# Weight ring cut from 60 to 52 blocks, with operands split into smaller pieces and handed back in parts as their products finish

A Trainium2 kernel in Tile, reviewed for correctness before it was run.

## The reference

~~~python
import jax, jax.numpy as jnp
from jax import lax
import numpy as np
D_MODEL = 4096
BATCH = 1
SEQ = 256
DEPTH = 1
N_BRANCHES = 2
POOL_WIDTH = D_MODEL // 2
CONV_WIDTH = D_MODEL // 2
POOL_WINDOWS = (2, 4, 8, 16)
N_POOL_GROUPS = len(POOL_WINDOWS)
POOL_GROUP_DIM = POOL_WIDTH // N_POOL_GROUPS
CONV_K = 3
NORM_EPS = 1e-6
SPLIT_SIZES = (POOL_WIDTH, POOL_WIDTH, CONV_WIDTH, CONV_WIDTH, CONV_WIDTH, CONV_WIDTH,
               N_BRANCHES * D_MODEL)
PROJ_WIDTH = sum(SPLIT_SIZES)
SPLIT_POINTS = tuple(int(v) for v in np.cumsum(SPLIT_SIZES)[:-1])
kernel_name = "hybrid_pool_shortconv_gated_merge"
def rmsnorm(x, w):
    xf = x.astype(jnp.float32)
    y = xf * lax.rsqrt(jnp.mean(xf * xf, axis=-1, keepdims=True) + NORM_EPS)
    return (y * w.astype(jnp.float32)).astype(x.dtype)
def causal_multiscale_pool(u, pool_w, pool_scale):
    b, s, _ = u.shape
    ug = u.reshape(b, s, N_POOL_GROUPS, POOL_GROUP_DIM).astype(jnp.float32)
    cs = lax.cumsum(ug, axis=1)
    cs_pad = jnp.concatenate([jnp.zeros((b, 1, N_POOL_GROUPS, POOL_GROUP_DIM), jnp.float32), cs], axis=1)
    t1 = jnp.arange(1, s + 1, dtype=jnp.float32)
    pooled = []
    for g, w in enumerate(POOL_WINDOWS):
        upper = cs_pad[:, 1:, g]
        lower = jnp.concatenate([jnp.zeros((b, w - 1, POOL_GROUP_DIM), jnp.float32),
                                 cs_pad[:, : s + 1 - w, g]], axis=1)
        count = jnp.minimum(t1, jnp.float32(w))[None, :, None]
        pooled.append((upper - lower) / count - ug[:, :, g])
    pooled = jnp.stack(pooled, axis=2).astype(u.dtype)
    mixed = jnp.einsum('bsgc,gcd->bsgd', pooled, pool_w)
    return mixed.reshape(b, s, POOL_WIDTH) * pool_scale
def causal_gated_shortconv(u, b_gate, c_gate, conv_w, conv_b):
    s = u.shape[1]
    v = c_gate * u
    vpad = jnp.pad(v, ((0, 0), (CONV_K - 1, 0), (0, 0)))
    y = conv_b + sum(conv_w[k] * vpad[:, k:k + s] for k in range(CONV_K))
    return b_gate * y
def setup_inputs(seed: int = 0) -> dict:
    key = jax.random.key(seed)
    ks = jax.random.split(key, 11)
    d = D_MODEL
    x = jax.random.normal(ks[0], (BATCH, SEQ, d), jnp.float32)
    norm_w = 1.0 + 0.02 * jax.random.normal(ks[1], (DEPTH, d), jnp.float32)
    w_in = jax.random.normal(ks[2], (DEPTH, d, PROJ_WIDTH), jnp.float32) * d ** -0.5
    pool_w = jax.random.normal(ks[3], (DEPTH, N_POOL_GROUPS, POOL_GROUP_DIM, POOL_GROUP_DIM), jnp.float32) * POOL_GROUP_DIM ** -0.5
    pool_scale = 1.0 + 0.1 * jax.random.normal(ks[4], (DEPTH, POOL_WIDTH), jnp.float32)
    conv_w = jax.random.normal(ks[5], (DEPTH, CONV_K, CONV_WIDTH), jnp.float32) * CONV_K ** -0.5
    conv_b = 0.02 * jax.random.normal(ks[6], (DEPTH, CONV_WIDTH), jnp.float32)
    gate_b = 0.02 * jax.random.normal(ks[7], (DEPTH, N_BRANCHES, d), jnp.float32)
    w_branch = jax.random.normal(ks[8], (DEPTH, N_BRANCHES, POOL_WIDTH, d), jnp.float32) * POOL_WIDTH ** -0.5
    w_out = jax.random.normal(ks[9], (DEPTH, d, d), jnp.float32) * d ** -0.5
    final_norm_w = 1.0 + 0.02 * jax.random.normal(ks[10], (d,), jnp.float32)
    return {"x": x, "norm_w": norm_w, "w_in": w_in, "pool_w": pool_w,
            "pool_scale": pool_scale, "conv_w": conv_w, "conv_b": conv_b,
            "gate_b": gate_b, "w_branch": w_branch, "w_out": w_out,
            "final_norm_w": final_norm_w}
def reference(x, norm_w, w_in, pool_w, pool_scale, conv_w, conv_b, gate_b, w_branch, w_out, final_norm_w):
    b, s, d = x.shape
    for l in range(DEPTH):
        h = rmsnorm(x, norm_w[l])
        proj = jnp.einsum('bsd,de->bse', h, w_in[l])
        u_p, z_p, u_c, b_c, c_c, z_c, g_logit = jnp.split(proj, SPLIT_POINTS, axis=-1)
        y_pool = causal_multiscale_pool(u_p, pool_w[l], pool_scale[l]) * jax.nn.silu(z_p)
        y_conv = causal_gated_shortconv(u_c, b_c, c_c, conv_w[l], conv_b[l]) * jax.nn.silu(z_c)
        ys = jnp.stack([y_pool, y_conv], axis=2)
        br = jnp.einsum('bsnc,ncd->bsnd', ys, w_branch[l])
        gates = jax.nn.sigmoid(g_logit.reshape(b, s, N_BRANCHES, d) + gate_b[l])
        merged = jnp.sum(gates * br, axis=2)
        x = x + jnp.einsum('bsd,de->bse', merged, w_out[l])
    return rmsnorm(x, final_norm_w)
_drawn_inputs = setup_inputs
def setup_inputs(seed=0):
    import zlib
    import numpy as np
    out = dict(_drawn_inputs(seed))
    spreads = {}
    factors = {'norm_w': 3.857, 'conv_b': 40.237, 'gate_b': 8.0, 'final_norm_w': 8.125, 'pool_scale': 8.0}
    for name, (base, spread) in spreads.items():
        noise = np.random.default_rng([zlib.crc32(name.encode()), seed]).standard_normal(out[name].shape)
        drawn = base * np.exp(spread * noise) if base else spread * noise
        out[name] = __import__('jax').numpy.asarray(drawn.astype(out[name].dtype))
    for name, factor in factors.items():
        out[name] = (out[name] * factor).astype(out[name].dtype)
    return out
~~~

## The kernel before

This version passed the check below.

Parts that the change does not touch are left out, as marked.

~~~python
from collections import deque
from contextlib import ExitStack
import concourse.bass as bass
import concourse.tile as tile
from concourse import mybir
from concourse.masks import make_identity
from concourse._compat import with_exitstack
F32 = mybir.dt.float32
F32R = mybir.dt.float32r
BF16 = mybir.dt.bfloat16
AF = mybir.ActivationFunctionType
ALU = mybir.AluOpType
P = 128
T = 256
D = 4096
HALF = D // 2
NU = 1024
NH = 512
EPS = 1e-6
WINDOWS = (2, 4, 8, 16)
KB = 256
NP_X, NS_X = 10, 6
NP_Y, NS_Y = 6, 2
RING = 60
NRAW = 3
AHEAD = 3
TICK = 6
WARM = 10
TAIL = 3
@with_exitstack
def hybrid_block(ctx: ExitStack, tc: tile.TileContext, x, norm_w, w_in, pool_w, pool_scale,
                 conv_w, conv_b, gate_b, w_branch, w_out, final_norm_w, out):
    nc = tc.nc
    xf, of = x[0], out[0]
    win, wbr, wout, pw = w_in[0], w_branch[0], w_out[0], pool_w[0]
    pin = tc.keep_in_program_order
    def act(dst, src, func=AF.Copy, **kw):
        return pin(nc.scalar.activation(dst, src, func, **kw))
    def tt(dst, a, b, op):
# ... lines 40 to 42 left out
    def add(dst, a, b):
        return tt(dst, a, b, ALU.add)
    def sub(dst, a, b):
        return tt(dst, a, b, ALU.subtract)
    def stt(dst, a, s, b, op0, op1, **kw):
        return pin(nc.vector.scalar_tensor_tensor(out=dst, in0=a, scalar=s, in1=b, op0=op0, op1=op1, **kw))
    def load(dst, src):
        return pin(nc.sync.dma_start(dst, src))
    def move(dst, src):
        return pin(nc.gpsimd.dma_start(dst, src))
    const = ctx.enter_context(tc.tile_pool(name="const", bufs=1))
    PSUM = bass.MemoryType.PSUM
    psum = ctx.enter_context(tc.tile_pool(name="psum", bufs=1, space=PSUM))
    dram = ctx.enter_context(tc.tile_pool(name="dram", bufs=1, space=bass.MemoryType.DRAM))
    def sb(name, shape, dt=F32):
        return const.tile(shape, dt, name=name)
    arena = sb("arena", [P, (4 * NP_X + 7 * NS_X) * KB], F32R)
    ring = sb("ring", [P, RING * KB], F32R)
    raw = sb("raw", [P, NRAW, 2 * NU])
    R = sb("R", [P, 2, NU])
    E = sb("E", [P, 2, NU])
    Y = sb("Y", [P, 2, NU])
    V = sb("V", [P, 2, NH])
# ... lines 66 to 73 left out
    PE0 = psum.tile([P, 2, NH], F32, name="sums0")
    PE1 = [psum.tile([P, NH], F32, name=f"sums1{n}") for n in range(2)]
    PF = [psum.tile([P, NH], F32, name=f"shared{i}") for i in range(4)]
    gates_d = dram.tile([2, 4, P, 2, NU], F32, name="gates_d")
    y_d = dram.tile([2, 2, P, 4, 2, T], F32, name="y_d")
    m_d = dram.tile([4, P, 4, 2, T], F32, name="m_d")
    z_d = dram.tile([2, P, 2, NU], F32, name="z_d")
    o_d = dram.tile([3, P, 2, NU], F32, name="o_d")
    xrows = xf.rearrange("(t p) d -> p t d", p=P)
    xhome = (R, E, Y, R)
    def xs(a, b, t=None):
        q = xhome[a // NU]
        s = slice(a % NU, (b - 1) % NU + 1)
        return q[:, :, s] if t is None else q[:, t, s]
    def load_x(a, b, queue=None):
        pin((queue or nc.sync).dma_start(xs(a, b), xrows[:, :, a:b]))
    opening = ExitStack()
    ctx.enter_context(opening)
    op = opening.enter_context(tc.tile_pool(name="opening", bufs=1))
# ... lines 93 to 99 left out
        return arena[:, o:o + 7 * KB].rearrange("p (a o c) -> p a o c", a=2, o=7)
    def sp_slot(i):
        o = 4 * KB * NP_X + 7 * KB * i
        return arena[:, o:o + 4 * KB].rearrange("p (a k t c) -> p a k t c", a=2, k=2, t=2)
    Q3, Q5, Q6, Q7, A12, A22, A11, A21 = range(8)
    class Operand:
        def __init__(self, kind, view, region):
            self.kind, self.view, self.region = kind, view, region
            self.ready = False
    busy = {}
    class Ring:
        def __init__(self, size):
            self.size, self.head, self.live = size, 0, []
        def alloc(self, n):
            at = self.head if self.head + n <= self.size else 0
            for a, m, _ in self.live:
                if at < a + m and a < at + n:
                    return None
            if at == 0 and self.head + n > self.size and any(a >= self.head for a, _, _ in self.live):
                return None
            block = [at, n, False]
            self.live.append(block)
            self.head = at + n
            return block
        def release(self, block):
            block[2] = True
            while self.live and self.live[0][2]:
                self.live.pop(0)
    rg = Ring(RING)
    def piece(block, off, n):
        o = (block[0] + off) * KB
        return ring[:, o:o + n * KB]
    class Step:
        def __init__(self, unit, kind, src=None, op=None, **kw):
            self.unit, self.kind, self.src, self.op = unit, kind, src, op
            self.__dict__.update(kw)
            self.raw = None
            self.pre = []
        def micros(self):
            r = None if self.src is None else self.raw
            def both(block):
                self.h = piece(block, 0, 8).rearrange("p (k n) -> p k n", k=2)
                self.l = piece(block, 8, 8).rearrange("p (k n) -> p k n", k=2)
                self.block = block
                q = r.rearrange("p (k n) -> p k n", k=2)
                if self is steps[0]:
                    for k in range(2):
                        act(self.h[:, k], q[:, k])
                        sub(self.l[:, k], q[:, k], self.h[:, k].bitcast(F32))
                else:
                    act(self.h, q)
                    sub(self.l, q, self.h.bitcast(F32))
            if self.kind in "PN":
                return self.pre + [(16, None, both)]
            if self.kind == "S":
                q = r.rearrange("p (i n) -> p i n", i=4)
                tv = V
                def sums(_):
                    add(tv, q[:, 0:1].to_broadcast([P, 2, NH]), q[:, 1:3])
                def direct(block):
                    self.bd = block
                    self.dh = piece(block, 0, 6).rearrange("p (i n) -> p i n", i=3)
                    self.dl = piece(block, 6, 6).rearrange("p (i n) -> p i n", i=3)
                    act(self.dh, q[:, 1:4])
                    add(q[:, 0], tv[:, 0], q[:, 2])
                    sub(self.dl, q[:, 1:4], self.dh.bitcast(F32))
                    add(q[:, 1], q[:, 0], q[:, 3])
                def t13(block):
                    self.b13 = block
                    self.h13 = piece(block, 0, 4).rearrange("p (i n) -> p i n", i=2)
                    self.l13 = piece(block, 4, 4).rearrange("p (i n) -> p i n", i=2)
                    act(self.h13, tv)
                    sub(self.l13, tv, self.h13.bitcast(F32))
                def t24(block):
                    self.b24 = block
                    self.h24 = piece(block, 0, 4).rearrange("p (i n) -> p i n", i=2)
                    self.l24 = piece(block, 4, 4).rearrange("p (i n) -> p i n", i=2)
                    act(self.h24, q[:, 0:2])
                    sub(self.l24, q[:, 0:2], self.h24.bitcast(F32))
                return self.pre + [(0, None, sums), (12, None, direct), (8, None, t13), (8, None, t24)]
            if self.kind == "B":
                def parts(block):
                    self.block = block
                    self.h = piece(block, 0, 8).rearrange("p (t n) -> p t n", t=2)
                    self.l = piece(block, 8, 8).rearrange("p (t n) -> p t n", t=2)
                    act(self.h, R)
                    sub(self.l, R, self.h.bitcast(F32))
                return [(16, lambda: self.unit.flags.get("base"), parts)]
            if self.kind == "M":
                g = self.g
                e = E.rearrange("p a n -> p (a n)")[:, g * 1024:(g + 1) * 1024].rearrange(
                    "p (k t) -> p k t", k=4)
                def weights(block):
                    self.bw = block
                    self.h = piece(block, 0, 8).rearrange("p (k n) -> p k n", k=4)
                    self.l = piece(block, 8, 8).rearrange("p (k n) -> p k n", k=4)
                    q = r.rearrange("p (k n) -> p k n", k=4)
                    act(self.h, q)
                    sub(self.l, q, self.h.bitcast(F32))
                def pooled(block):
                    self.ba = block
                    self.ah = piece(block, 0, 4).rearrange("p (k t) -> p k t", k=4)
                    self.al = piece(block, 4, 4).rearrange("p (k t) -> p k t", k=4)
                    act(self.ah, e)
                    sub(self.al, e, self.ah.bitcast(F32))
                return [(16, None, weights), (8, lambda: self.unit.flags.get(f"pooled{g}"), pooled)]
        def groups(self):
            gs = []
            if self is steps[0]:
                for k in range(2):
                    for i in range(3):
                        for t in range(2):
                            for n in range(2):
                                cs = slice(n * NH, (n + 1) * NH)
                                ah, al = self.op.standing(k, t)
                                h, l = self.h[:, k, cs], self.l[:, k, cs]
                                gs.append([("E", t, n), [((ah, h), (al, h), (ah, l))[i]], None])
                gs[-1][2] = [self.block]
            elif self.kind in "PN":
                for t in self.toks:
                    for n in self.halves:
                        cs = slice(n * NH, (n + 1) * NH)
                        mm = {"E": [], "F": []}
                        for k in range(2):
                            ah, al = self.op.standing(k, t)
                            h, l = self.h[:, k, cs], self.l[:, k, cs]
                            mm["F" if self.kind == "N" and k == 0 else "E"] += [(ah, h), (ah, l), (al, h)]
                        gs += [[(b, t, n), mm[b], None] for b in "FE" if mm[b]]
                if self.final:
                    gs[-1][2] = [self.block]
            elif self.kind == "S":
                prods = {"M1": (A11, self.dh, self.dl, 0, ("F", 0, 0)),
                         "N3": (Q3, self.dh, self.dl, 1, ("E", 0, 0)),
                         "M2": (A12, self.dh, self.dl, 2, ("E", 0, 1)),
                         "N5": (Q5, self.h13, self.l13, 0, ("F", 0, 1)),
                         "N7": (Q7, self.h13, self.l13, 1, ("F", 1, 0)),
                         "N6": (Q6, self.h24, self.l24, 0, ("F", 1, 1)),
                         "N4": (A22, self.h24, self.l24, 1, ("E", 1, 1))}
                order = ("N3", "M2", "N4", "M1", "N5", "N7", "N6") if self.closing else (
                    "M1", "N3", "M2", "N5", "N7", "N6", "N4")
                v = self.op.view
                left = {id(self.bd): [self.bd, 3], id(self.b13): [self.b13, 2], id(self.b24): [self.b24, 2]}
                which = {"M1": self.bd, "N3": self.bd, "M2": self.bd, "N5": self.b13, "N7": self.b13,
                         "N6": self.b24, "N4": self.b24}
                for nm in order:
                    o, h, l, i, bank = prods[nm]
                    mm = [(v[:, 0, o], h[:, i]), (v[:, 0, o], l[:, i]), (v[:, 1, o], h[:, i])]
                    e = left[id(which[nm])]
                    e[1] -= 1
                    gs.append([bank, mm, [e[0]] if e[1] == 0 else None])
            return gs
    class Unit:
        def __init__(self, name, src, seq, ops, epi, scaled=False, before=None, dst=None):
            self.name, self.scaled, self.before, self.epi, self.dst = name, scaled, before, epi, dst or R
            self.flags = {}
            self.steps = []
            for kind, i in seq:
                if kind in "PSN":
                    self.steps.append(Step(self, kind, src(i).rearrange("(k p) n -> p k n", p=P), ops[i],
                                           toks=(0, 1), halves=(0, 1), final=True, closing=False))
                elif kind == "B":
                    self.steps.append(Step(self, "B", band=i))
                elif kind == "M":
                    self.steps.append(Step(self, "M", pw[i].rearrange("(k p) n -> p k n", p=P), g=i % 2))
            self.s = any(st.kind == "S" for st in self.steps)
            self.n = any(st.kind == "N" for st in self.steps)
            main = [st for st in self.steps if st.kind in "PSN"]
            if main[-1].kind == "S":
                main[-1].closing = True
            self.total, self.seen = {}, {}
            for st in main:
                if st.kind in "PN":
                    for t in range(2):
                        for n in range(2):
                            for k in "FE":
                                b = (k, t, n)
                                more = (6 if k == "E" else 0) if st.kind == "P" else 3
# ... lines 277 to 283 left out
    SHARED = [("F", t, n) for t in range(2) for n in range(2)]
# ... lines 285 to 289 left out
    def evacuate(u, t):
        dst = E if u.s or u.n else u.dst
        kw = dict(scale=rin[:, t:t + 1]) if u.scaled else {}
        if t == 0:
            act(dst[:, t], PE0.rearrange("p n c -> p (n c)"), **kw)
        else:
            for n in range(2):
                act(dst[:, t, n * NH:(n + 1) * NH], PE1[n], **kw)
    def join(u):
        u.flags["joined"] = True
        def q(t, n):
            return u.dst[:, t, n * NH:(n + 1) * NH]
        act(q(0, 1), shared(0))
        add(q(1, 0), q(0, 1), shared(3))
        add(q(1, 1), q(1, 0), shared(2))
        sub(q(0, 0), shared(1), q(1, 0))
        sub(q(1, 0), q(0, 0), shared(2))
    def combine(u):
        d = u.dst
# ... lines 309 to 312 left out
        elif u.n:
            for i in range(4):
                cs = slice((i % 2) * NH, (i % 2 + 1) * NH)
                add(d[:, i // 2, cs], shared(i), E[:, i // 2, cs])
        u.flags["base"] = True
    def transposes(src, done):
        items = []
# ... lines 320 to 380 left out
    def in_unit(name, col, epi, seq=None, **kw):
# ... lines 382 to 384 left out
        return units[-1]
    def conv_units(c, first=False):
        base = 2 * HALF + c * NU
        def c_epi(u):
# ... lines 389 to 409 left out
        def b_epi(u):
            return [lambda: move(E, z_d[c])] + gap(6) + [lambda: mul(R, R, E)] + gap(4) + transposes(R, gate) + [
                lambda: put(y_d[1, c], chan(Y))]
        in_unit(f"cu{c}", base, lambda u: [], seq=seq_0 if first else None, dst=Y)
        in_unit(f"cc{c}", base + 2 * HALF, c_epi)
        in_unit(f"cz{c}", base + 3 * HALF, z_epi)
        in_unit(f"cb{c}", base + HALF, b_epi)
    def pool_units(c):
# ... lines 418 to 422 left out
        in_unit(f"pu{c}", c * NU, lambda u: [])
        return units[-1]
    def make_bands(c):
        if c == 0:
            pool = bands_open.enter_context(tc.tile_pool(name="bands", bufs=1))
            band_pool.update(cnt=pool.tile([P, 2], F32, name="cnt"),
                             bands=pool.tile([P, 2, T], F32R, name="bands"),
                             edge=pool.tile([P, 2, P], F32R, name="edge"),
                             ic=pool.tile([P, 16], F32, name="ic"))
# ... lines 432 to 449 left out
            pin(nc.vector.tensor_scalar(out=cnt[:, g:g + 1], in0=cnt[:, g:g + 1], scalar1=-1.0, scalar2=None,
                                        op0=ALU.mult))
            stt(bands[:, g, 0:P], ident, cnt[:, g:g + 1], fb[:, 0:P], ALU.mult, ALU.add)
            pin(nc.vector.tensor_copy(bands[:, g, P:T], fb[:, P:T]))
    def band_sums(st):
        c = st.band
        for b in range(8):
            g = b // 4
            o = shared(b // 2)[:, (b % 2) * T:(b % 2 + 1) * T]
            cs = slice(b * P, (b + 1) * P)
            bands, edge = band_pool["bands"], band_pool["edge"]
            pin(nc.tensor.matmul(o, st.h[:, 0, cs], bands[:, g], start=True, stop=False))
            pin(nc.tensor.matmul(o, st.l[:, 0, cs], bands[:, g], start=False, stop=False))
            pin(nc.tensor.matmul(o[:, P:T], st.h[:, 1, cs], edge[:, g], start=False, stop=False))
            pin(nc.tensor.matmul(o[:, P:T], st.l[:, 1, cs], edge[:, g], start=False, stop=True))
        rg.release(st.block)
        e = chan(E)
        for i in range(2):
            w = WINDOWS[2 * c + i]
            for j in (2 * i, 2 * i + 1):
                act(e[:, 2 * j:2 * j + 2], bankview(j), scale=1.0 / w)
                mul(e[:, 2 * j:2 * j + 2, 0:w - 1], bankview(j)[:, :, 0:w - 1],
                    band_pool["ic"][:, None, 0:w - 1].to_broadcast([P, 2, w - 1]))
            st.unit.flags[f"pooled{i}"] = True
    def mix(st):
        g = st.g
        for t in range(2):
            o = shared(2 * g + t)
            ts = slice(t * P, (t + 1) * P)
            for k in range(4):
                for i, (a, b) in enumerate(((st.ah, st.h), (st.ah, st.l), (st.al, st.h))):
                    pin(nc.tensor.matmul(o, a[:, k, ts], b[:, k], start=(k, i) == (0, 0), stop=(k, i) == (3, 2)))
        rg.release(st.bw)
        rg.release(st.ba)
        cs = slice(g * NH, (g + 1) * NH)
        for t in range(2):
            mul(R[:, t, cs], shared(2 * g + t), Y[:, t, cs])
        if g == 1:
            c = st.c
            def copy(j):
                act(chan(E)[:, 2 * j:2 * j + 2], bankview(j))
            queue.extend(gap(3) + transposes(R, copy) + [lambda: put(y_d[0, c], chan(E))])
    def gate_unit(n, c, before=None):
        def start():
            if before:
                before()
            move(Y[:, 0], gate_b[0, n, None, c * NU:(c + 1) * NU].to_broadcast([P, NU]))
        def epi(u):
            return gap(2) + [lambda: add(R, R, Y[:, 0:1].to_broadcast([P, 2, NU]))] + gap(3) + [
# ... lines 499 to 501 left out
    def branch_unit(n, c):
        def epi(u):
# ... lines 504 to 508 left out
            return items + [lambda: mul(R, R, E), None, lambda: add(R, R, Y)] + gap(5) + pairs(
                transposes(R, copy)) + [
                lambda: c < 3 and put(m_d[c], chan(Y)), lambda: merged.update({c: now[0] + (STORED if c < 3 else 0)})]
        def src(i):
            return wbr[n][2 * i * P:(2 * i + 2) * P, c * NU:(c + 1) * NU]
        units.append(Unit(f"b{n}_{c}", src, seq_y, y_ops[n], epi,
                          before=None if n else lambda: move(Y, gates_d[n, c])))
        return units[-1]
    merged = {}
    def out_unit(c):
        cs = slice(c * NU, (c + 1) * NU)
        def start():
            move(Y[:, 0], final_norm_w[None, cs].to_broadcast([P, NU]))
        def epi(u):
            def square():
                for t in range(2):
                    act(E[:, t], R[:, t], AF.Square, accum_out=ossq[:, t, c:c + 1])
            return [lambda: move(E, xrows[:, :, cs])] + gap(10) + [lambda: add(R, R, E)] + gap(3) + [
                square, lambda: mul(R, R, Y[:, 0:1].to_broadcast([P, 2, NU])), lambda: move(o_d[c], R)]
        def src(i):
            return wout[2 * i * P:(2 * i + 2) * P, cs]
        seq = seq_even if c else seq_x
        if c == 3:
            ps, ss = list(range(NP_X)), list(range(NP_X, NP_X + NS_X))
            at = {1 + (len(ps) + NS_X - TAIL - 2) * i // (NS_X - 1) for i in range(NS_X)}
            seq = [("S", ss.pop(0)) if i in at else ("P", ps.pop(0)) for i in range(NP_X + NS_X)]
        units.append(Unit(f"o{c}", src, seq, m_ops, epi, before=start))
        return units[-1]
    def fill_p(o, src):
        act(o.view[:, 0], src)
        sub(o.view[:, 1], src, o.view[:, 0].bitcast(F32))
        o.ready = True
    def sums_s(st):
        sub(st[:, Q5], st[:, A21], st[:, A22])
        sub(st[:, Q6], st[:, Q5], st[:, A11])
        sub(st[:, Q7], st[:, A11], st[:, A21])
        add(st[:, Q3], st[:, A12], st[:, Q6])
    def fill_s(o, st):
        sums_s(st)
        act(o.view[:, 0], st[:, 0:7])
        sub(o.view[:, 1], st[:, 0:7], o.view[:, 0].bitcast(F32))
        o.ready = True
    def fill_direct(o, src):
        if o.kind == "P":
            for k in range(2):
                act(o.view[:, 0, 1 - k], src[:, k])
            for k in range(2):
                sub(o.view[:, 1, 1 - k], src[:, k], o.view[:, 0, 1 - k].bitcast(F32))
        else:
            st = stages[0]
            sub(st[:, Q5], src[:, 0, 1], src[:, 1, 1])
            sub(st[:, Q6], st[:, Q5], src[:, 0, 0])
            sub(st[:, Q7], src[:, 0, 0], src[:, 0, 1])
# ... lines 562 to 582 left out
    class Direct:
        def __init__(self, o, src, free, ready):
            self.o, self.free, self.ready, self.src = o, free, ready, src
            self.at, self.st = None, None
        def fill(self):
            fill_direct(self.o, self.src)
    fills = deque()
    now = [0]
    LANDING, STORED = 6, 7
    def pop_fill(force=False):
        now[0] += 1
        if fills and fills[0].free():
            f = fills[0]
            if isinstance(f, Direct):
# ... lines 597 to 599 left out
                assert not force
            elif f.at is not None and (force or now[0] >= f.at + LANDING):
                fills.popleft().fill()
                return
        used = [f.st for f in fills if f.at is not None]
        nxt = next((f for f in fills if f.at is None), None)
        if nxt is None or isinstance(nxt, Direct) or not nxt.ready():
            return
        st = next((q for q in stages if not any(q is u for u in used)), None)
        if st is not None:
            nxt.fetch(st)
    def later(o, src, free, ready):
        fills.append(Fill(o, src, free, ready))
    conv_units(0, first=True)
    conv_units(1)
    with_band = []
    for c in range(2):
        with_band.append(pool_units(c))
    for n_, c_ in [(n_, c_) for c_ in range(4) for n_ in range(2)]:
        gate_unit(n_, c_)
    last_x = units[-1]
    for c in range(4):
        branch_unit(0, c)
        branch_unit(1, c)
    last_y = units[-2], units[-1]
    for c in range(4):
        out_unit(c)
    def insert(u, c, owner):
        main = u.steps
        b = Step(owner, "B", band=c)
        ms = [Step(owner, "M", pw[2 * c + g].rearrange("(k p) n -> p k n", p=P), g=g, c=c) for g in range(2)]
# ... lines 631 to 634 left out
        while ssteps:
            seq.append(ssteps.pop(0))
            if rest:
                seq.append(rest.pop(0))
        seq += rest
        for s in main:
            s.closing = False
        if seq[-1].kind == "S":
            seq[-1].closing = True
        u.steps = seq
    for c in range(2):
        i = units.index(with_band[c])
        insert(units[i + 1], c, units[i])
    steps = [s for u in units for s in u.steps]
    for u in units:
        for s in u.steps:
            s.host = u
    last = units[-1]
    assert all(s.kind == "P" for s in last.steps[-TAIL:])
    tail = last.steps[-TAIL:]
    def uses(o):
        return sum(1 for s in steps if s.op is o)
    for o in x_ops + y_ops[0] + y_ops[1] + m_ops:
        o.left = uses(o)
    def freed(prev):
        return lambda: prev is None or prev.left == 0
    by_region = {o.region: o for o in x_ops}
    rows = op.tile([P, P], F32, name="rows")
    ones = op.tile([P, P], F32, name="ones")
    rbc = op.tile([P, T], F32, name="rbc")
    std = op.tile([P, P], F32, name="std")
    extra = ring[:, (RING - NS_X) * KB:].rearrange("p (j a c) -> p j a c", j=NS_X, a=2) if NS_X else None
    rg.size = RING - NS_X
    warm = op.tile([P, 2 * P], BF16, name="warm")
    pin(nc.vector.memset(warm, 0.0))
    make_identity(nc, ident)
    pin(nc.gpsimd.memset(ones, 1.0))
    def warm_up(n):
        for _ in range(n):
            pin(nc.tensor.matmul(shared(3)[:, 0:2 * P], warm[:, 0:P], warm, start=True, stop=True))
    warm_up(WARM)
    rows_n = op.tile([32, P], F32, name="rows_n")
# ... lines 677 to 696 left out
    def square(c):
        for t in range(2):
            sl = xs(c * NH, (c + 1) * NH, t)
            junk = sa[:, 4 * t:4 * t + 4].rearrange("p o c -> p (o c)")
            if t == 0:
# ... lines 702 to 707 left out
    def spread():
        for t, q in enumerate((rows, std)):
            pin(nc.tensor.matmul(shared(2)[:, t * P:(t + 1) * P], ones, q, start=True, stop=True))
    def spread_out():
        pin(nc.vector.tensor_copy(rbc, shared(2)[:, 0:T]))
# ... lines 713 to 722 left out
    def x_direct(p):
# ... lines 724 to 727 left out
        for k in range(2):
            stt(o.view[:, 1, 1 - k], b[:, k].rearrange("p (t c) -> p t c", t=2), col(p, k),
                o.view[:, 0, 1 - k].bitcast(F32), ALU.mult, ALU.subtract)
        o.ready = True
    def x_stage(j):
        p = NP_X + j
# ... lines 734 to 746 left out
    def x_fill(j):
# ... lines 748 to 751 left out
        act(extra[:, j, 0], st[:, A21])
        sub(o.view[:, 1], st[:, 0:7], o.view[:, 0].bitcast(F32))
        sub(extra[:, j, 1], st[:, A21], extra[:, j, 0].bitcast(F32))
        o.ready = True
    for j in range(NS_X):
        o = x_ops[NP_X + j]
        o.standing = lambda k, t, o=o, j=j: (
            (extra[:, j, 0], extra[:, j, 1]) if (k, t) == (0, 1) else
            tuple(o.view[:, a, {(0, 0): A11, (1, 0): A12, (1, 1): A22}[k, t]] for a in range(2)))
    def before(i, fn, *args):
        steps[i].pre.append((0, None, lambda _: fn(*args)))
    def norm():
        rstd_of(ssq, rin, "rin")
    squares = {2: (0,), 3: (1,), 4: (5, 4), 5: (2,), 6: (6, 3), 7: (7,)}
    staged = {9: 5, 10: 5, 11: 6, 12: 7, 13: 8, 14: 8, 15: 9}
    for i in range(len(units[0].steps) + 2):
        if i < NP_X:
            before(i, x_direct, i)
# ... lines 770 to 784 left out
        if 11 <= i < 11 + NS_X:
            before(i, x_fill, i - 11)
        if 10 <= i < 10 + NS_X:
            before(i, x_sums, i - 10)
    loaded = [s for s in steps if s.src is not None]
    for i, s in enumerate(loaded):
        s.load_index = i
    state = dict(limit=0, nl=0, np=0, micros=None, prepared=0, now=0, mm=0)
    queue = deque()
    def issue_load(s):
        i = s.load_index
        r = raw[:, i % NRAW]
        if s.kind == "M":
            load(r.rearrange("p (k n) -> p k n", k=4), s.src)
        elif i == 0:
            for k in range(2):
                load(r.rearrange("p (k n) -> p k n", k=2)[:, k], s.src[:, k])
        else:
            load(r.rearrange("p (k n) -> p k n", k=2), s.src)
        s.raw = r
    def pump():
        while True:
            moved = False
            nl = state["nl"]
            if nl < len(loaded) and (nl < NRAW or loaded[nl - NRAW].prepared):
                issue_load(loaded[nl])
                state["nl"] += 1
                if nl < 3:
                    for a, b in (((T, NH),), ((NH, NU),), ((NU, 2 * NU), (2 * NU, 3 * NU)))[nl]:
                        load_x(a, b)
                moved = True
            i = state["np"]
            if i < len(steps) and i <= state["limit"]:
                s = steps[i]
                if s.src is None or s.raw is not None:
                    if state["micros"] is None:
                        state["micros"] = deque(s.micros())
                    if state["micros"]:
                        size, guard, fn = state["micros"][0]
                        if guard is None or guard():
                            block = rg.alloc(size) if size else True
                            if block is not None:
                                state["micros"].popleft()
                                fn(block)
                                moved = True
                    if not state["micros"]:
                        s.prepared = True
                        state["micros"] = None
                        state["np"] += 1
                        moved = True
            if not moved:
                return
    for s in steps:
        s.prepared = False
    def tick():
        if queue:
            f = queue.popleft()
            if f:
                f()
        pop_fill()
    def multiply(u, st, group):
        b, mm, release = group
        ps = bank_of(b)
        for lhs, rhs in mm:
            n = u.seen.get(b, 0)
            pin(nc.tensor.matmul(ps, lhs, rhs, start=n == 0, stop=n == u.total[b] - 1))
            u.seen[b] = n + 1
        for block in release or ():
            rg.release(block)
        state["mm"] += len(mm)
    def after_group(u, b):
        if b[0] == "E" and u is not last:
            t = b[1]
            if u.closed(("E", t, 0), ("E", t, 1)) and not u.flags.get(f"e{t}"):
                u.flags[f"e{t}"] = True
                evacuate(u, t)
        while state["mm"] >= TICK:
            state["mm"] -= TICK
            tick()
        state["limit"] = state["now"] + min(AHEAD, state["now"] + 1)
        pump()
    load_x(0, T)
    params()
    pump()
# ... lines 869 to 878 left out
    def queue_fills():
        for n in range(2):
            for i in order_of(seq_y):
                o = y_ops[n][i]
                later(o, y_d[n, i // 4][:, i % 4].rearrange("p k t -> p (k t)"), freed(o.prev), lambda: True)
        for i in order_of(seq_x):
            o = m_ops[i]
            c = i // 4
            if c < 3:
                later(o, m_d[c][:, i % 4].rearrange("p k t -> p (k t)"), freed(o.prev), lambda c=c: c in merged and now[0] >= merged[c])
            else:
                src = chan(Y)[:, 2 * (i % 4):2 * (i % 4) + 2].rearrange("p k (t c) -> p k t c", t=2)
                fills.append(Direct(o, src, freed(o.prev), lambda: 3 in merged))
    def run_step(u, st):
        if st.kind == "B":
            band_sums(st)
            state["mm"] += 10
            after_group(u, ("F", 0, 0))
            return
        if st.kind == "M":
            mix(st)
            state["mm"] += 24
            after_group(u, ("F", 0, 0))
            return
        while not st.op.ready:
            pop_fill(True)
        gs = st.groups()
        for i, g in enumerate(gs):
            multiply(u, st, g)
            if i == len(gs) - 1:
                st.op.left -= 1
            after_group(u, g[0])
    for u in units:
        if u is units[1]:
            opening.close()
            rg.size = RING
            make_bands(0)
        if u.name == "pu1":
            make_bands(1)
        if u is last_x:
            bands_open.close()
            more = ctx.enter_context(tc.tile_pool(name="more", bufs=1))
            stages.append(more.tile([P, 8, P], F32, name="sb"))
            queue_fills()
        if u is last:
            break
        for st in u.steps:
            assert st.prepared, (u.name, st.kind)
            run_step(u, st)
            state["now"] += 1
            if u.s and not u.flags.get("joined") and st is not u.steps[-1] and u.closed(*SHARED):
                assert not queue, u.name
                join(u)
# ... lines 932 to 1004 left out
_INS = ["x", "norm_w", "w_in", "pool_w", "pool_scale", "conv_w", "conv_b", "gate_b", "w_branch",
        "w_out", "final_norm_w"]
_OUTS = [((1, 256, 4096), "float32")]
def kernel(**inputs):
# ... lines 1009 to 1015 left out
    for name in _INS:
        a = _np.ascontiguousarray(inputs[name])
        arrays[f"in_{name}_dram"] = a
        args.append(nc.dram_tensor(f"in_{name}_dram", a.shape, _mybir.dt.from_np(a.dtype), kind="ExternalInput").ap())
    for i, (shape, dtype) in enumerate(_OUTS):
        dt = _mybir.dt.from_np(_np.dtype(dtype))
        args.append(nc.dram_tensor(f"out_{i}_dram", shape, dt, kind="ExternalOutput").ap())
# ... lines 1023 to 1027 left out
~~~

## The change

The ring that holds the high and low parts of the weights shrinks by eight 1 KiB units per partition. To keep preparation running ahead in less space, a plain step now takes two 8-unit blocks, one per column half. A Strassen-type step stores each operand's high and low parts side by side, so four units can return to the ring after each product. Plain steps walk the column halves outermost so that the first half frees early, and the very first weight load is split the same way.

~~~diff
--- before.py
+++ after.py
@@ -20,9 +20,9 @@
 WINDOWS = (2, 4, 8, 16)
 KB = 256
 NP_X, NS_X = 10, 6
 NP_Y, NS_Y = 6, 2
-RING = 60
+RING = 52
 NRAW = 3
 AHEAD = 3
 TICK = 6
 WARM = 10
@@ -111,20 +111,26 @@
         def __init__(self, size):
             self.size, self.head, self.live = size, 0, []
         def alloc(self, n):
             at = self.head if self.head + n <= self.size else 0
-            for a, m, _ in self.live:
+            for a, m, _, _ in self.live:
                 if at < a + m and a < at + n:
                     return None
-            if at == 0 and self.head + n > self.size and any(a >= self.head for a, _, _ in self.live):
+            if at == 0 and self.head + n > self.size and any(a >= self.head for a, *_ in self.live):
                 return None
-            block = [at, n, False]
+            block = [at, n, 0, n]
             self.live.append(block)
             self.head = at + n
             return block
-        def release(self, block):
-            block[2] = True
+        def release(self, block, n):
+            block[2] += n
             while self.live and self.live[0][2]:
+                first = self.live[0]
+                first[0] += first[2]
+                first[1] -= first[2]
+                first[2] = 0
+                if first[1]:
+                    break
                 self.live.pop(0)
     rg = Ring(RING)
     def piece(block, off, n):
         o = (block[0] + off) * KB
@@ -133,48 +139,47 @@
         def __init__(self, unit, kind, src=None, op=None, **kw):
             self.unit, self.kind, self.src, self.op = unit, kind, src, op
             self.__dict__.update(kw)
             self.raw = None
+            self.ending = False
             self.pre = []
         def micros(self):
             r = None if self.src is None else self.raw
-            def both(block):
-                self.h = piece(block, 0, 8).rearrange("p (k n) -> p k n", k=2)
-                self.l = piece(block, 8, 8).rearrange("p (k n) -> p k n", k=2)
-                self.block = block
-                q = r.rearrange("p (k n) -> p k n", k=2)
-                if self is steps[0]:
-                    for k in range(2):
-                        act(self.h[:, k], q[:, k])
-                        sub(self.l[:, k], q[:, k], self.h[:, k].bitcast(F32))
-                else:
-                    act(self.h, q)
-                    sub(self.l, q, self.h.bitcast(F32))
+            def half(n):
+                def f(block):
+                    self.blocks[n] = block
+                    self.h[n] = piece(block, 0, 4).rearrange("p (k n) -> p k n", k=2)
+                    self.l[n] = piece(block, 4, 4).rearrange("p (k n) -> p k n", k=2)
+                    q = r.rearrange("p (k n) -> p k n", k=2)[:, :, n * NH:(n + 1) * NH]
+                    act(self.h[n], q)
+                    sub(self.l[n], q, self.h[n].bitcast(F32))
+                return f
             if self.kind in "PN":
-                return self.pre + [(16, None, both)]
+                self.blocks, self.h, self.l = [None] * 2, [None] * 2, [None] * 2
+                return self.pre + [(8, None, half(0)), (8, None, half(1))]
             if self.kind == "S":
                 q = r.rearrange("p (i n) -> p i n", i=4)
                 tv = V
                 def sums(_):
                     add(tv, q[:, 0:1].to_broadcast([P, 2, NH]), q[:, 1:3])
                 def direct(block):
                     self.bd = block
-                    self.dh = piece(block, 0, 6).rearrange("p (i n) -> p i n", i=3)
-                    self.dl = piece(block, 6, 6).rearrange("p (i n) -> p i n", i=3)
+                    d = piece(block, 0, 12).rearrange("p (i a n) -> p i a n", i=3, a=2)
+                    self.dh, self.dl = d[:, :, 0], d[:, :, 1]
                     act(self.dh, q[:, 1:4])
                     add(q[:, 0], tv[:, 0], q[:, 2])
                     sub(self.dl, q[:, 1:4], self.dh.bitcast(F32))
                     add(q[:, 1], q[:, 0], q[:, 3])
                 def t13(block):
                     self.b13 = block
-                    self.h13 = piece(block, 0, 4).rearrange("p (i n) -> p i n", i=2)
-                    self.l13 = piece(block, 4, 4).rearrange("p (i n) -> p i n", i=2)
+                    t = piece(block, 0, 8).rearrange("p (i a n) -> p i a n", i=2, a=2)
+                    self.h13, self.l13 = t[:, :, 0], t[:, :, 1]
                     act(self.h13, tv)
                     sub(self.l13, tv, self.h13.bitcast(F32))
                 def t24(block):
                     self.b24 = block
-                    self.h24 = piece(block, 0, 4).rearrange("p (i n) -> p i n", i=2)
-                    self.l24 = piece(block, 4, 4).rearrange("p (i n) -> p i n", i=2)
+                    t = piece(block, 0, 8).rearrange("p (i a n) -> p i a n", i=2, a=2)
+                    self.h24, self.l24 = t[:, :, 0], t[:, :, 1]
                     act(self.h24, q[:, 0:2])
                     sub(self.l24, q[:, 0:2], self.h24.bitcast(F32))
                 return self.pre + [(0, None, sums), (12, None, direct), (8, None, t13), (8, None, t24)]
             if self.kind == "B":
@@ -205,29 +210,29 @@
                 return [(16, None, weights), (8, lambda: self.unit.flags.get(f"pooled{g}"), pooled)]
         def groups(self):
             gs = []
             if self is steps[0]:
-                for k in range(2):
+                for n in range(2):
                     for i in range(3):
                         for t in range(2):
-                            for n in range(2):
-                                cs = slice(n * NH, (n + 1) * NH)
+                            for k in range(2):
                                 ah, al = self.op.standing(k, t)
-                                h, l = self.h[:, k, cs], self.l[:, k, cs]
+                                h, l = self.h[n][:, k], self.l[n][:, k]
                                 gs.append([("E", t, n), [((ah, h), (al, h), (ah, l))[i]], None])
-                gs[-1][2] = [self.block]
+                    gs[-1][2] = [(self.blocks[n], 8)]
             elif self.kind in "PN":
-                for t in self.toks:
-                    for n in self.halves:
-                        cs = slice(n * NH, (n + 1) * NH)
-                        mm = {"E": [], "F": []}
-                        for k in range(2):
-                            ah, al = self.op.standing(k, t)
-                            h, l = self.h[:, k, cs], self.l[:, k, cs]
-                            mm["F" if self.kind == "N" and k == 0 else "E"] += [(ah, h), (ah, l), (al, h)]
-                        gs += [[(b, t, n), mm[b], None] for b in "FE" if mm[b]]
-                if self.final:
-                    gs[-1][2] = [self.block]
+                order = [(t, n) for n in self.halves for t in self.toks]
+                if self.ending:
+                    order = [(t, n) for t in self.toks for n in self.halves]
+                for t, n in order:
+                    mm = {"E": [], "F": []}
+                    for k in range(2):
+                        ah, al = self.op.standing(k, t)
+                        h, l = self.h[n][:, k], self.l[n][:, k]
+                        mm["F" if self.kind == "N" and k == 0 else "E"] += [(ah, h), (ah, l), (al, h)]
+                    gs += [[(b, t, n), mm[b], None] for b in "FE" if mm[b]]
+                    if self.final and t == self.toks[-1]:
+                        gs[-1][2] = [(self.blocks[n], 8)]
             elif self.kind == "S":
                 prods = {"M1": (A11, self.dh, self.dl, 0, ("F", 0, 0)),
                          "N3": (Q3, self.dh, self.dl, 1, ("E", 0, 0)),
                          "M2": (A12, self.dh, self.dl, 2, ("E", 0, 1)),
@@ -237,17 +242,14 @@
                          "N4": (A22, self.h24, self.l24, 1, ("E", 1, 1))}
                 order = ("N3", "M2", "N4", "M1", "N5", "N7", "N6") if self.closing else (
                     "M1", "N3", "M2", "N5", "N7", "N6", "N4")
                 v = self.op.view
-                left = {id(self.bd): [self.bd, 3], id(self.b13): [self.b13, 2], id(self.b24): [self.b24, 2]}
-                which = {"M1": self.bd, "N3": self.bd, "M2": self.bd, "N5": self.b13, "N7": self.b13,
-                         "N6": self.b24, "N4": self.b24}
                 for nm in order:
                     o, h, l, i, bank = prods[nm]
                     mm = [(v[:, 0, o], h[:, i]), (v[:, 0, o], l[:, i]), (v[:, 1, o], h[:, i])]
-                    e = left[id(which[nm])]
-                    e[1] -= 1
-                    gs.append([bank, mm, [e[0]] if e[1] == 0 else None])
+                    block = {"M": self.bd, "N": self.bd}[nm[0]] if nm in ("M1", "N3", "M2") else (
+                        self.b13 if nm in ("N5", "N7") else self.b24)
+                    gs.append([bank, mm, [(block, 4)]])
             return gs
     class Unit:
         def __init__(self, name, src, seq, ops, epi, scaled=False, before=None, dst=None):
             self.name, self.scaled, self.before, self.epi, self.dst = name, scaled, before, epi, dst or R
@@ -461,9 +463,9 @@
             pin(nc.tensor.matmul(o, st.h[:, 0, cs], bands[:, g], start=True, stop=False))
             pin(nc.tensor.matmul(o, st.l[:, 0, cs], bands[:, g], start=False, stop=False))
             pin(nc.tensor.matmul(o[:, P:T], st.h[:, 1, cs], edge[:, g], start=False, stop=False))
             pin(nc.tensor.matmul(o[:, P:T], st.l[:, 1, cs], edge[:, g], start=False, stop=True))
-        rg.release(st.block)
+        rg.release(st.block, 16)
         e = chan(E)
         for i in range(2):
             w = WINDOWS[2 * c + i]
             for j in (2 * i, 2 * i + 1):
@@ -478,10 +480,10 @@
             ts = slice(t * P, (t + 1) * P)
             for k in range(4):
                 for i, (a, b) in enumerate(((st.ah, st.h), (st.ah, st.l), (st.al, st.h))):
                     pin(nc.tensor.matmul(o, a[:, k, ts], b[:, k], start=(k, i) == (0, 0), stop=(k, i) == (3, 2)))
-        rg.release(st.bw)
-        rg.release(st.ba)
+        rg.release(st.bw, 16)
+        rg.release(st.ba, 8)
         cs = slice(g * NH, (g + 1) * NH)
         for t in range(2):
             mul(R[:, t, cs], shared(2 * g + t), Y[:, t, cs])
         if g == 1:
@@ -651,8 +653,10 @@
             s.host = u
     last = units[-1]
     assert all(s.kind == "P" for s in last.steps[-TAIL:])
     tail = last.steps[-TAIL:]
+    for u in units:
+        u.steps[-1].ending = True
     def uses(o):
         return sum(1 for s in steps if s.op is o)
     for o in x_ops + y_ops[0] + y_ops[1] + m_ops:
         o.left = uses(o)
@@ -796,10 +800,11 @@
         r = raw[:, i % NRAW]
         if s.kind == "M":
             load(r.rearrange("p (k n) -> p k n", k=4), s.src)
         elif i == 0:
-            for k in range(2):
-                load(r.rearrange("p (k n) -> p k n", k=2)[:, k], s.src[:, k])
+            for n in range(2):
+                cs = slice(n * NH, (n + 1) * NH)
+                load(r.rearrange("p (k n) -> p k n", k=2)[:, :, cs], s.src[:, :, cs])
         else:
             load(r.rearrange("p (k n) -> p k n", k=2), s.src)
         s.raw = r
     def pump():
@@ -848,10 +853,10 @@
         for lhs, rhs in mm:
             n = u.seen.get(b, 0)
             pin(nc.tensor.matmul(ps, lhs, rhs, start=n == 0, stop=n == u.total[b] - 1))
             u.seen[b] = n + 1
-        for block in release or ():
-            rg.release(block)
+        for block, n in release or ():
+            rg.release(block, n)
         state["mm"] += len(mm)
     def after_group(u, b):
         if b[0] == "E" and u is not last:
             t = b[1]
~~~

## The check

The check is the build for the chip, then a run in the instruction-level simulator with its race detector on. The run must end, and the outputs must be finite and agree with the reference within bounds. The ways it can end:

A. it passes
B. a data race: two accesses to the same memory (SBUF, PSUM or DRAM) that nothing orders, a PSUM bank conflict among them
C. a semaphore race: a wait that different increments can meet, or an increment or clear that is not ordered with a wait and can change what the wait sees
D. deadlock or hang: instructions wait on each other for ever, whether the build finds the cycle, the simulator stops, or the run times out
E. NaN or inf turns up in an output or on the way
F. wrong values: finite, but they differ from the reference by more than the check allows
G. a read of memory that was never written or still holds another tile's data, or an access out of bounds
H. the build refuses the kernel: no space, an operand or instruction that the hardware rules do not allow, or a check of the builder such as low-precision accumulation
I. the chip stops the program with an error

## The review, before the run

**Ring release against read order (least trusted).** `release(block, n)` records only a count. `first[0] += first[2]; first[1] -= first[2]` always frees the front of the oldest block. That is right only if pieces are consumed in layout order.

The layout of `direct` is `"p (i a n) -> p i a n"`, so i=0 (M1) holds units 0–3, i=1 (N3) holds 4–7 and i=2 (M2) holds 8–11. The ordinary order M1, N3, M2, N5, N7, N6, N4 reads i = 0,1,2; 0,1; 0,1, so front release is exact there.

The closing order is `("N3", "M2", "N4", "M1", "N5", "N7", "N6")`. After N3, `[(block, 4)]` frees units 0–3, which M1 has not read. After M2, units 4–7 are freed as well. N4 credits 4 units to `b24`. Once N7 empties `b13`, those credits free N6's operand before N6 runs. The old code counted uses per whole block, so any order was safe.

**Can the freed units be taken in time?** `multiply` releases, then `after_group` calls `pump()` after every group.
- Take a closing S step at ring offset a. It holds 12+8+8 = 28 units, and preparation ahead fills the other 24 with three 8-unit halves of following P steps. `AHEAD` permits this.
- After N3, 4 units are free and an 8-unit request fails.
- After M2, 8 units are free and `alloc(8)` returns a. `half(n)` writes its high part over a..a+3, where M1's `dh` and `dl` lie.
- If 4 units were already idle just before a, the overwrite comes one group earlier, after N3.
- M1 is issued two groups after M2 and multiplies by another step's weights.

Tile sees an ordered write and then an ordered read of `ring`, so there is no race. M1 goes to shared bank ("F",0,0), which `join` adds into all four quadrants. The result is finite and wrong.

**Does a closing step exist?** The sequences are left out.
- `main[-1].closing = True` fires whenever a unit ends in S.
- `insert` clears `closing` on its rearranged steps, which suggests the default sequence ends in S.
- The shared banks also seem to serve the previous epilogue's transposes, which pushes S steps late.
- The last output unit builds its own order so as to end in P.

Everything rests on this point.

**Ring capacity.** At a step's last group all earlier blocks are free. S needs 28 units plus at most 11 wasted at the wrap, which fits in 52, and in 46 during the opening. M needs 24. The three tail P steps need six blocks of 8. Offsets are multiples of 4, and 52 holds six such blocks from any residue 0 or 4 mod 8. `assert st.prepared` should hold.

**Opening.** `extra` moves with `RING` to units 46–51 while `rg.size` is 46, so there is no overlap. `x_fill` is attached one step later than its use. It still runs in time, since step i−1 is fully prepared by the end of step i−2 and step i's `pre` items need no space.

**P and N steps.** Each half is its own block; where `self.final` holds it is released at `t == self.toks[-1]`, after both tokens. In the `ending` order the release still follows the last reader. For N the E group comes last and carries the release.

**Step 0.** Each ("E", t, n) bank gets 3×2 = 6 matmuls, as before. `start` and `stop` follow `u.seen`, so the reordering is safe. The two loads cover disjoint column halves.

**Shapes.** `dh[:, i]` remains 512 contiguous elements. The strided `bitcast(F32)` keeps the element size. Start alignment is unchanged.

**V, raw and E.** Micros run in sequence within a step, and a raw slot is reloaded only after `loaded[nl - NRAW].prepared`. These are safe.

**B and M.** They release whole blocks with matching counts (16, 16, 8).

**Space and order.** SBUF use falls and all instructions but those of `make_identity` stay pinned in program order, so a new deadlock is unlikely.

Chances: A 0.24, B 0.02, C 0.01, D 0.02, E 0.02, F 0.64, G 0.02, H 0.02, I 0.01.

Forecast: F.

## The result

The version gave wrong values.

~~~text
output 0 (1, 256, 4096): relative error 9.455e-01 (under 2e-2 is asked for); farthest at (0, 240, 951): -21.907922744750977 for 19.367570877075195
~~~

## The repair

A later version passed the same check. Against the failing version:

~~~diff
--- before.py
+++ after.py
@@ -15,19 +15,19 @@
 D = 4096
 HALF = D // 2
 NU = 1024
 NH = 512
 EPS = 1e-6
 WINDOWS = (2, 4, 8, 16)
 KB = 256
 NP_X, NS_X = 10, 6
 NP_Y, NS_Y = 6, 2
-RING = 52
+RING = 56
 NRAW = 3
 AHEAD = 3
 TICK = 6
 WARM = 10
 TAIL = 3
 @with_exitstack
 def hybrid_block(ctx: ExitStack, tc: tile.TileContext, x, norm_w, w_in, pool_w, pool_scale,
                  conv_w, conv_b, gate_b, w_branch, w_out, final_norm_w, out):
     nc = tc.nc
@@ -237,24 +237,27 @@
                          "N3": (Q3, self.dh, self.dl, 1, ("E", 0, 0)),
                          "M2": (A12, self.dh, self.dl, 2, ("E", 0, 1)),
                          "N5": (Q5, self.h13, self.l13, 0, ("F", 0, 1)),
                          "N7": (Q7, self.h13, self.l13, 1, ("F", 1, 0)),
                          "N6": (Q6, self.h24, self.l24, 0, ("F", 1, 1)),
                          "N4": (A22, self.h24, self.l24, 1, ("E", 1, 1))}
                 order = ("N3", "M2", "N4", "M1", "N5", "N7", "N6") if self.closing else (
                     "M1", "N3", "M2", "N5", "N7", "N6", "N4")
                 v = self.op.view
+                left = {}
                 for nm in order:
                     o, h, l, i, bank = prods[nm]
                     mm = [(v[:, 0, o], h[:, i]), (v[:, 0, o], l[:, i]), (v[:, 1, o], h[:, i])]
                     block = {"M": self.bd, "N": self.bd}[nm[0]] if nm in ("M1", "N3", "M2") else (
                         self.b13 if nm in ("N5", "N7") else self.b24)
-                    gs.append([bank, mm, [(block, 4)]])
+                    left[id(block)] = left.get(id(block), 0) + 4
+                    done = left[id(block)] == block[3]
+                    gs.append([bank, mm, [(block, block[3] if self.closing else 4)] if done or not self.closing else None])
             return gs
     class Unit:
         def __init__(self, name, src, seq, ops, epi, scaled=False, before=None, dst=None):
             self.name, self.scaled, self.before, self.epi, self.dst = name, scaled, before, epi, dst or R
             self.flags = {}
             self.steps = []
             for kind, i in seq:
                 if kind in "PSN":
                     self.steps.append(Step(self, kind, src(i).rearrange("(k p) n -> p k n", p=P), ops[i],
~~~

## Which parts matter

Each of these was run through the same check:

- only the part of the repair at lines 24 to 24 (from `RING = 52`) of the failing version: gave wrong values ("output 0 (1, 256, 4096): relative error 8.756e-01 (under 2e-2 is asked for); farthest at (0, 141, 1516): 7.107039451599121 for -30.961517333984375")
- only the part of the repair at lines 246 to 246 (from `for nm in order:`) of the failing version: gave wrong values, as before
- the repair without its part at lines 24 to 24 (from `RING = 52`) of the failing version: passed the check
- the repair without its part at lines 251 to 251 (from `gs.append([bank, mm, [(block, 4)]])`) of the failing version: gave wrong values ("output 0 (1, 256, 4096): relative error 8.756e-01 (under 2e-2 is asked for); farthest at (0, 141, 1516): 7.107039451599121 for -30.961517333984375")

## Why

**The fault.** The failing version gives ring space back by count, from the front of a block:

`block[2] += n`
`first[0] += first[2]`
`first[1] -= first[2]`

The caller cannot say which units are finished. The scheme is correct only if, at each return, the pieces at the front of the block are ones already consumed. Every product of an S step returns four units through `gs.append([bank, mm, [(block, 4)]])`, whatever the order of the products.

The layout `"p (i a n) -> p i a n"` puts index i of a block at units 4i to 4i+3. The `direct` block therefore holds M1 in units 0–3, N3 in 4–7 and M2 in 8–11. The ordinary order M1, N3, M2, N5, N7, N6, N4 reads every block front to back.

A closing step uses `("N3", "M2", "N4", "M1", "N5", "N7", "N6")`, and the count then names the wrong units:

- After N3, units 0–3 of `bd` are returned, although M1 has not read them.
- After M2, units 4–7 are returned, so eight adjacent units are open.
- N4 credits four units to `b24`. When N7 empties `b13`, the loop reaches `b24` and frees its units 0–3, which N6 still has to read.

`multiply` releases after each group, and `after_group` then calls `pump()`. The next block can therefore be allocated over M1's or N6's operand, and `act` and `sub` write another step's parts there. The later product multiplies by those weights. All values stay finite, so the check reports a relative error of 9.455e-01. The overwrite and the later read are ordered accesses to one tile, `ring`, which leaves the race detector nothing to report.

**What the runs decide.** In the repair, a step that is not closing still releases four units per product, so only closing steps change. In them, nothing is returned until `left` for the block reaches `block[3]`, its original size, and then the whole block goes. The repair without this part gave wrong values (8.756e-01). The repair without `RING = 56` passed. This shows that closing steps occur, although the sequences are left out, and that their early releases are the cause.

`RING = 56` alone failed with 8.756e-01 in place of 9.455e-01. A different size places the blocks differently and can damage other data, which agrees with the overwrite. The larger ring is not needed. The part at line 246 alone adds only an unused `left = {}`, and it gave wrong values as before.

The gated release is a cure, since no unit of a block is free before its last reader has been issued. It gives up early return in closing steps only. The split halves of P and N steps, the new group order, the reordered first step, the split first load, and the 16 and 8 unit releases of B and M stay in the version that passed, so they are not at fault.

**Not settled.** The evidence does not show which units end in a closing step, whether M1's operand, N6's or both were overwritten, or how the element (0, 240, 951) came to its value. Giving the closing step a layout that matches its product order should also work (not run).

## On a chip

A chip would compute the same wrong product, because the overwrite of the ring and the later matmul that reads it are both in the program, in that order. This rests on the code; no run on a chip is shown.

## The review in hindsight

The review named the cause and the right letter. The deciding step was to set the layout of `direct` beside the closing order: "After N3, `[(block, 4)]` frees units 0–3, which M1 has not read." It also found a second exposed operand, N6's, freed through N4's early credit to `b24`.

It then asked whether the freed space could be taken in time and answered with `pump()` running after every group. It noted that four units idle just before the step's first block would bring the overwrite one group earlier. That fits the run in which `RING = 56` alone still failed.

Its one open point was whether a closing step exists, since the sequences are left out. It inferred this mainly from `main[-1].closing = True` and from `insert` clearing the flag. The failing run without the gated release, beside the passing run with it, confirms it. The other areas it called safe, such as the split P halves and the first step, remain in the version that passed. No real flaw shows.

## What to carry to other kernels

When a ring or pool changes from whole-block release to partial release by count, list the order of reads beside the order of the pieces in memory, for every order the code can choose. Where the two differ, a count that frees from the front can return a piece that is still to be read; there the release must name the piece or wait for the last reader, or the layout must be made to match the order of the reads. Changing the ring's size is no test of such a fault: here it only changed the wrong numbers. A race detector stays silent when the early overwrite and the late read are properly ordered accesses to one tile.
